# A change to a kernel

A Trainium2 kernel in raw Bass. Each change is traced through the code before it is run; then its result is given, and at the end why.

## The inputs

From the reference program:

~~~python
D_MODEL = 1024
BATCH = 1
SEQ = 512
DEPTH = 1
CHUNK = 64
N_META = 16
Q_BLOCK = 128
HEAD_DIM = 64
ROPE_DIM = HEAD_DIM // 4
ROPE_THETA = 500000.0
SB_HEADS = 8
DSA_HEADS = 8
KV_LATENT = 128
NOPE_DIM = HEAD_DIM - ROPE_DIM
IDX_HEADS = 8
IDX_DIM = 64
TOPK_MAX = 256
N_GROUPS = 4
EXP_PER_GROUP = 8
N_EXPERTS = N_GROUPS * EXP_PER_GROUP
TOP_E = 2
D_EXPERT = 512
EXPERT_BLOCK = 128
NORM_EPS = 1e-6
SB_W = SB_HEADS * HEAD_DIM
DSA_W = DSA_HEADS * HEAD_DIM
SPLITS = (SB_W, SB_W, SB_W, DSA_W, KV_LATENT, ROPE_DIM, IDX_HEADS * IDX_DIM, IDX_DIM, IDX_HEADS, D_MODEL, D_MODEL)
IN_WIDTH = 3 * SB_W + DSA_W + KV_LATENT + ROPE_DIM + IDX_HEADS * IDX_DIM + IDX_DIM + IDX_HEADS + 2 * D_MODEL
D_MIX = D_MODEL
CONV_CH = D_MIX // 2
CONV_GROUPS = 8
CONV_K = 3
N_HEADS = 8
N_KV_HEADS = 2
ATTN_WIDTH = N_HEADS * HEAD_DIM
KV_WIDTH = N_KV_HEADS * HEAD_DIM
IN_WIDTH_2 = 3 * CONV_CH + ATTN_WIDTH + 2 * KV_WIDTH
WINDOW = 128
BLOCK = 128
N_BUCKETS = 32
MAX_DISTANCE = 128
def setup_inputs(seed=0):
    out = dict(first_inputs(seed))
    for name, value in second_inputs(seed + 1).items():
        if name != "x":
            out[name + "_2"] = value
    return out
def setup_inputs(seed=0):
    import zlib
    import numpy as np
    out = dict(_drawn_inputs(seed))
    spreads = {}
    factors = {'b_group': 2.943,
     'b_router': 2.982,
     'q_norm_g_2': 4.786,
     'k_norm_g_2': 4.656,
     'sinks_2': 200.0}
    for name, (base, spread) in spreads.items():
        noise = np.random.default_rng([zlib.crc32(name.encode()), seed]).standard_normal(out[name].shape)
        drawn = base * np.exp(spread * noise) if base else spread * noise
        out[name] = jnp.asarray(drawn.astype(out[name].dtype))
    for name, factor in factors.items():
        out[name] = (out[name] * factor).astype(out[name].dtype)
    return out
~~~

## The kernel

This version passes the check below. Parts that the changes do not touch are left out, as marked.

~~~python
import numpy as np
import concourse.bass as bass
from concourse import mybir
from concourse.alu_op_type import AluOpType as ALU
from contextlib import ExitStack
from functools import partial
F32 = mybir.dt.float32
F32R = mybir.dt.float32r
U32 = mybir.dt.uint32
I32 = mybir.dt.int32
ACT = mybir.ActivationFunctionType
AX = mybir.AxisListType.X
T = 512
META = 16
TK = T + META
EPS = 1e-6
class Steps:
    def __init__(self, sem, by):
        self.sem, self.by, self.n, self.at, self.total = sem, by, 0, {}, None
# ... lines 20 to 28 left out
    def __getitem__(self, name):
        name = name if isinstance(name, tuple) else (name,)
        return self.sem, 1 if self.total is None else self.at[name]
    def now(self):
        return self.sem, self.n
    def end(self):
        return self.sem, 1 if self.total is None else self.total
    def restart(self):
        self.total, self.n = self.n, 0
class Counted:
    def then_inc(self, sem, value):
        return self
    def __call__(self, *args, **kw):
        return self
class Engine:
    def __init__(self, eng, counting):
        self.eng, self.counting, self.seen = eng, counting, {}
    def wait_ge(self, sem, value):
        if value > self.seen.get(id(sem), 0):
            self.seen[id(sem)] = value
            if not self.counting:
                self.eng.wait_ge(sem, value)
    def of(self, method):
        return Counted() if self.counting else method
# ... lines 53 to 63 left out
class Vector(Engine):
    def __init__(self, eng, counting):
# ... lines 66 to 71 left out
        self.match_replace = self.of(eng.match_replace)
        self.tensor_tensor_scan = self.of(eng.tensor_tensor_scan)
        self.tensor_tensor_reduce = self.of(eng.tensor_tensor_reduce)
        self.transpose = self.of(eng.transpose)
class Pool(Engine):
    def __init__(self, eng, counting):
# ... lines 78 to 84 stand in the diff
        super().__init__(eng, counting)
        self.dma_start = self.of(eng.dma_start)
ARENA = 53200
RING = 4096
O_TEMP = 16384
O_XT = 40960
O_CST = 45184
O_WORK = 47360
C_ID, C_ONE, C_NEG, C_TRI, C_UP, C_TRIM, C_SEL, C_M8, C_BLK, C_IOTA, C_SWAP = (
    0, 128, 256, 384, 512, 640, 768, 1008, 1016, 1144, 1272)
C_N = 1400
V_MIX, V_FFN, V_FIN, V_N1, V_N2, V_BADA, V_COND, V_CONV, V_CG, V_AG, V_QG, V_KG = (
    0, 8, 16, 24, 32, 40, 88, 96, 108, 112, 116, 117)
V_N = 118
# ... lines 99 to 101 left out
class Stage:
    def __init__(self, counter, name, engines):
        has = engines.split()
        self.pe = counter(name + "_pe") if "pe" in has else None
        self.ac = counter(name + "_act") if "ac" in has else None
        self.dv = counter(name + "_dve") if "dv" in has else None
        self.po = counter(name + "_pool") if "po" in has else None
    def all(self):
        return [x for x in (self.pe, self.ac, self.dv, self.po) if x is not None]
# ... lines 111 to 113 left out
def build(nc, A, ctx):
    with nc.sbuf_tensor("arena", [128, ARENA], F32) as AR:
        pass
    PS = ctx.enter_context(nc.psum_tensor("psum", [128, 8, 512], F32))
    counters = []
    def counter(name, by=1):
        counters.append(Steps(ctx.enter_context(nc.semaphore(name)), by))
        return counters[-1]
    def dma_counter(name):
        return counter("d_" + name, 16)
    names = {}
    def alias(off, words):
        if (off, words) not in names:
            with ExitStack() as before:
                if off:
                    before.enter_context(nc.sbuf_tensor(f"before_{off}_{words}", [128, off], F32))
                with nc.sbuf_tensor(f"rounded_{off}_{words}", [128, words], F32R) as r:
                    names[off, words] = r
        return names[off, words]
    def parts(tensor, a):
        return tensor[:, :].rearrange("p (s a b) -> p s a b", s=2, a=a)
    def at(off, n):
        return AR[:, off:off + n]
    def at3(off, a, b):
        return AR[:, off:off + a * b].rearrange("p (a b) -> p a b", a=a)
    def wait_all(eng, *stages):
        for stage in stages:
            for made in stage.all():
                eng.wait_ge(*made.end())
    XT = at3(O_XT, 8, TK)
    CST = at(O_CST, C_N)
    VEC = at(O_CST + C_N, V_N)
    SMALL = O_CST + C_N + V_N
    assert SMALL <= O_WORK
    IDENT = CST[:, C_ID:C_ID + 128]
    ONE = CST[:, C_ONE:C_ONE + 128]
# ... lines 150 to 154 left out
    MOD = at(SMALL, 48)
    SC8 = at(SMALL + 140, 8)
    assert SMALL + 148 <= O_WORK
    OW = O_WORK
# ... lines 159 to 162 left out
    KA = at3(o, 4, TK); o += 4 * TK
    QA = at3(o, 4, T); o += 4 * T
    VA = at3(o, 4, T); o += 4 * T
    QLAT = at3(o, 8, T); o_qlat = o; o += 8 * T
    QI = at3(o, 4, T); o_qi = o; o += 4 * T
    KI = at(o, TK); o += TK
# ... lines 169 to 173 left out
    WI = at3(o, 4, 8); o += 32
# ... lines 175 to 181 left out
    YA = at3(o, 4, T); o += 4 * T
    assert o <= O_XT, o
# ... lines 184 to 192 stand in the diff
    T2 = at(OW + 4 * TK, TK)
    QBN = at3(o_qlat, 4, T)
    ZERO = at(o_kmb + 3584, 512)
    assert o_kmb + 4096 <= O_XT
    CAP = 64
    NX = (1024 - 32) // CAP
    ROWS = 32 * CAP + NX * CAP
# ... lines 200 to 207 stand in the diff
        sp.dma_start(out=at(off, src.shape[1] if len(src.shape) == 2 else 4096), in_=src).then_inc(*ring[slot](*name))
    FULL, XONLY = halves(TK), [(0, T)]
    def inputs_sp(sp):
        sp.dma_start(out=MT, in_=A["metaT"]).then_inc(*d_gain())
        sp.dma_start(out=VEC, in_=A["vec"]).then_inc(*d_gain())
        xt = A["xT"].rearrange("(k p) t -> p k t", p=128)
        for i in range(4):
            sp.dma_start(out=XT[:, 2 * i:2 * i + 2, META:TK], in_=xt[:, 2 * i:2 * i + 2, :]).then_inc(*d_columns[i]("x", i))
        sp.dma_start(out=CST, in_=A["cst"]).then_inc(*d_in())
        for p in (0, 1):
            fetch(sp, p, p * RING, A["wp1"][p], "wp1", p)
        sp.dma_start(out=COS, in_=A["cos"]).then_inc(*d_tab())
        sp.dma_start(out=SIN, in_=A["sin"]).then_inc(*d_tab())
        sp.dma_start(out=WUK, in_=A["wukT"]).then_inc(*d_tab())
        sp.dma_start(out=WUV, in_=A["wuv"]).then_inc(*d_tab())
# ... lines 223 to 226 left out
        sp.dma_start(out=ybt[0:128 * n0, :].rearrange("(n p) c -> p n c", p=128),
                     in_=ZERO.unsqueeze(1).to_broadcast([128, n0, 512])).then_inc(*d_zero())
# ... lines 229 to 231 left out
        sp.dma_start(out=xb.rearrange("r (a c) -> (r a) c", a=2)[0:128 * nz, :].rearrange("(n p) c -> p n c", p=128),
                     in_=ZERO.unsqueeze(1).to_broadcast([128, nz, 512])).then_inc(*d_zero())
# ... lines 234 to 238 left out
    N1 = Stage(counter, "norm1", "pe ac dv po")
# ... lines 240 to 243 left out
    def norm1_pe(pe):
        pe.wait_ge(*d_in.end())
        for k in range(8):
            pe.wait_ge(*(N1.dv if k % 2 else N1.ac)["square", k])
            for i, (a, w) in enumerate(FULL):
                pe.matmul(PS[:, 5 + i, 0:w], ONE, SQ[:, k, a:a + w], k == 0, k == 7).then_inc(*N1.pe("sum", k, i))
    def norm1_ac(ac):
# ... lines 251 to 253 left out
        ac.activation(SC8, VEC[:, V_COND:V_COND + 8], ACT.Silu).then_inc(*N1.ac("cond"))
        ac.wait_ge(*N1.po["meta"])
        for k in (0, 2, 4, 6):
            ac.wait_ge(*d_columns[k // 2]["x", k // 2])
            ac.activation(SQ[:, k, :], XT[:, k, :], ACT.Square).then_inc(*N1.ac("square", k))
        for k in range(8):
            ac.activation(u_part(k, 0), XT[:, k, :], ACT.Copy, scale=gain(k)).then_inc(*N1.ac("upper", k))
        ac.wait_ge(*d_in.end())
    def norm1_dv(dv):
        gain = vec_gain(V_MIX)
        dv.wait_ge(*N1.po["meta"])
        for k in (1, 3, 5, 7):
            dv.wait_ge(*d_columns[k // 2]["x", k // 2])
            dv.tensor_tensor(SQ[:, k, :], XT[:, k, :], XT[:, k, :], ALU.mult).then_inc(*N1.dv("square", k))
        for k in range(8):
            dv.wait_ge(*N1.ac["upper", k])
# ... lines 270 to 272 left out
    def mean_dv(dv):
        dv.wait_ge(*N1.pe["sum", 7, 1])
        for i, (a, w) in enumerate(FULL):
            dv.tensor_scalar(RN[:, a:a + w], PS[:, 5 + i, 0:w], 1.0 / 1024, EPS, ALU.mult, ALU.add).then_inc(
                *(N1.dv("mean") if i else N1.dv()))
        dv.wait_ge(*N1.ac["root"])
        dv.reciprocal(RN, RN).then_inc(*N1.dv("scale"))
        dv.wait_ge(*N1.dv["scale"])
    def normed_dv(dv, k):
        dv.scalar_tensor_tensor(UT[:, k, :], XT[:, k, :], vec_gain(V_MIX)(k), RN, ALU.mult, ALU.mult).then_inc(*N1.dv("out", k))
# ... lines 283 to 305 stand in the diff
    RK = at(2 * RING + 3 * 2112 + T, TK)
    assert 2 * RING + 3 * 2112 + T + 2 * TK <= 4 * RING
    def ring2(p):
        return at3((p % 2) * RING, 8, 512)
    def proj_raw(j):
# ... lines 311 to 313 left out
        if j == 16:
            return at3(RING, 8, 136)[:, :, 0:128], ring[1]["wp1s"]
        return ring2(0)[:, :, 128 * (j - 17):128 * (j - 17) + 128], ring[0]["wp1", 5]
    def proj_sp(sp):
        def mod_pieces(a, b):
            for n in range(a, b):
# ... lines 320 to 350 stand in the diff
        for h in range(8):
            p0 = 64 * (h % 2) + 48
            sp.dma_start(out=QI[p0:p0 + 16, h // 2, :], in_=RI[16 * h:16 * h + 16, :]).then_inc(*d_rot())
        sp.dma_start(out=KI[48:64, :], in_=RK[0:16, :]).then_inc(*d_rot())
# ... lines 355 to 368 stand in the diff
            claim(*range(b, b + len(hs)))
            w = parts(WSP1[j % 3], 8)
            for i, (a, n) in enumerate(hs):
                for k in range(8):
                    pe.wait_ge(*N1.dv["lower", k])
# ... lines 374 to 377 left out
            ins.then_inc(*P.pe("chunk", j))
            if j in MOD_AT:
                mod_columns(MOD_AT[j])
        bank[5] = bank[6] = N1.dv["mean"]
# ... lines 382 to 387 left out
        pe.wait_ge(*ring[0]["wp1", 2])
        w = ring2(2)
        pe.wait_ge(*N1.dv["out", 7])
        for j in range(4):
            claim(VA_BANK[j])
            for k in range(8):
# ... lines 394 to 407 stand in the diff
            bank[QB_BANK[j]] = P.dv["qbn", j]
        def swapped(x, name, bs, m, hs, src):
            pe.wait_ge(*x)
            claim(*bs)
            for i, (a, n) in enumerate(hs):
                ins = pe.matmul(PS[0:m, bs[i], 0:n], SWAP[:, 48:64] if m == 16 else SWAP, src[:, a:a + n], True, True)
            ins.then_inc(*P.pe(name))
            for b in bs:
                bank[b] = P.dv[name[:2], "read"]
        project(12, 0, XONLY, META)
        bank[0] = P.dv["rb raw"]
        project(13, 4, FULL, 0)
        bank[4] = bank[5] = P.dv["kr raw"]
        swapped(P.dv["rb raw"], "rb swapped", [1], 128, XONLY, RB)
        project(14, 2, FULL, 0)
        bank[2] = bank[3] = P.dv["ckt"]
# ... lines 424 to 430 stand in the diff
            ins = pe.transpose(PS[:, 0, 128 * i:128 * i + 128], CKT[:, 128 * i:128 * i + 128], IDENT)
        ins.then_inc(*P.pe("ckv", 0))
        bank[0] = P.dv["ckv", 0]
        pe.transpose(PS[0:16, 1, 0:128], CKT[:, 512:528], IDENT).then_inc(*P.pe("ckv", 1))
        bank[1] = P.dv["ckv", 1]
        project(16, 6, XONLY, META)
        bank[6] = P.dv["ri raw"]
# ... lines 438 to 442 left out
        bank[2] = bank[3] = P.dv["rk", "read"]
        claim(0)
        w = at3(RING, 8, 136)
        for i in range(4):
            for k in range(8):
                ins = pe.matmul(PS[:, 0, 8 * i:8 * i + 8], UT[:, k, META + 128 * i:META + 128 * i + 128], w[:, k, 128:136],
# ... lines 449 to 455 stand in the diff
                scores_of(pe, 0)
            project(17 + j, 3 + j, XONLY, META)
            bank[3 + j] = P.dv["qi", j]
        claim(7)
        pe.wait_ge(*S.po["kmb"])
# ... lines 461 to 464 left out
        for x, h in enumerate(LATENT):
            p0 = 64 * (h % 2)
            claim(3 + x % 4)
            pe.matmul(PS[:, 3 + x % 4, :], WUK[p0:p0 + 48, h // 2, :], QBN[p0:p0 + 48, h // 2, :], True, True).then_inc(
# ... lines 469 to 473 left out
    def proj_ac(ac):
        made = [0]
        def ahead(j):
            while made[0] < min(j + 3, CHUNKS):
                i = made[0]
                made[0] += 1
                raw, there = proj_raw(i)
                ac.wait_ge(*there)
# ... lines 482 to 496 stand in the diff
            weights_ac(ac, 0, kt)
        ac.wait_ge(*S.pe["meta"])
        softplus(ac, PS[:, 7, :], EM, "meta soft")
        for x in (0, 2, 4, 6):
            h = LATENT[x]
            ac.wait_ge(*P.pe["qlat", h if h > 3 else 3])
# ... lines 503 to 509 stand in the diff
                i = made[0]
                made[0] += 1
                raw, there = proj_raw(i)
# ... lines 513 to 515 left out
                dv.tensor_tensor(v[:, 1], raw, v[:, 0].bitcast(F32), ALU.subtract).then_inc(*P.dv("split", i))
        def pair(x):
            return x.rearrange("p (a b) -> p a b", a=2)
        def rotate(name, a, b, m, n, base, out):
            nb = len(b.shape) - 1
            dv.wait_ge(*P.dv.now())
            dv.wait_ge(*P.pe[name + " swapped"])
            co, si, t1, t2, ou = (x[0:m, y:y + n] for x, y in ((COS, base), (SIN, base), (T1, 0), (T2, 0), (out, 0)))
            if nb == 2:
                co, si, t1, t2, ou = (pair(x) for x in (co, si, t1, t2, ou))
            dv.tensor_tensor(t1, a, co, ALU.mult).then_inc(*P.dv())
            dv.tensor_tensor(t2, b, si, ALU.mult).then_inc(*P.dv(name, "read"))
# ... lines 528 to 549 stand in the diff
            ahead(j)
            dv.wait_ge(*P.pe["chunk", j])
# ... lines 552 to 569 stand in the diff
        dv.tensor_tensor(VM.rearrange("p (h d) -> p h d", h=8), PS[:, 2, :].rearrange("p (h d) -> p h d", h=8),
                         CST[:, C_M8:C_M8 + 8].unsqueeze(2).to_broadcast([128, 8, 64]), ALU.mult).then_inc(*P.dv("vm"))
        for j in range(4):
# ... lines 573 to 584 stand in the diff
        rotate("rb", RB, PS[:, 1, :], 128, T, META, RB)
# ... lines 586 to 592 stand in the diff
        dv.tensor_tensor(pair(KI), PS[:, 4:6, 0:264], pair(RN), ALU.mult).then_inc(*P.dv("kin"))
        dv.wait_ge(*P.pe["ckv", 0])
        dv.tensor_copy(CKV[:, 0:4, :], PS[:, 0, :].rearrange("p (a b) -> p a b", a=4)).then_inc(*P.dv("ckv", 0))
# ... lines 596 to 614 stand in the diff
                    weights_dv(dv, 0, kt)
# ... lines 616 to 620 left out
        for x in (1, 3, 5, 7):
            h = LATENT[x]
            dv.wait_ge(*P.pe["qlat", h if h > 3 else 3])
# ... lines 624 to 629 stand in the diff
        for h in range(8):
# ... lines 631 to 640 stand in the diff
    OFF = [0, 512, 896, 1152]
    def by_tile(off):
        return [at(off + OFF[kt], NQ[kt]) for kt in range(4)]
    EX = [by_tile(OW + 2560 * i) for i in range(2)]
    PT = [by_tile(OW + 2560 * i + 1280) for i in range(2)]
    EM = EX[1][0]
# ... lines 647 to 661 left out
    def gate_upper(ac, i):
        if i > 2:
            ac.wait_ge(*D.pe["gate", i - 3])
        ac.wait_ge(*ring[(i // 4) % 2]["gates", i // 4])
        for half in range(2):
            ac.activation(GATE_HI[i % 3][half], gate_raw(i, half), ACT.Copy).then_inc(*D.ac("upper", i, half))
# ... lines 668 to 671 left out
                *D.po("lower", i, half))
# ... lines 673 to 691 stand in the diff
        wait_all(sp, P)
        wait_all(sp, S)
    def stick_pe(pe):
        bank = [None] * 8
        def claim(*bs):
            for b in bs:
                if bank[b] is not None:
                    pe.wait_ge(*bank[b])
        def scores(h):
# ... lines 701 to 707 stand in the diff
                scores(h + 1)
            halves_of = (PTH[i], PTL[i])
            for kt in (3, 2, 1, 0):
                pe.wait_ge(*S.dv["lower", h, kt])
                for x in range(2):
                    ins = pe.matmul(region(h, kt, 128 * kt), TRIR, halves_of[x][kt], False, kt == 3 and x == 1)
# ... lines 714 to 717 left out
                for x in AFTER[kt]:
                    bank[3 * i + x % 3 if x < 3 else 3 * i + 1] = S.ac["a", h, x]
            sel = SELR[:, 112 - 16 * h:240 - 16 * h]
# ... lines 721 to 723 left out
            ins.then_inc(*S.pe("sel", h))
# ... lines 725 to 742 stand in the diff
            pe.matmul(PS[:, j, :], VM2[:, 128 * j:128 * j + 128], PM, True, True).then_inc(*S.pe("meta y", j))
        wait_all(pe, S)
    def softplus(ac, z, e, *name):
        ac.activation(e, z, ACT.Abs).then_inc(*S.ac())
        ac.wait_ge(*S.ac.now())
        ac.activation(e, e, ACT.Exp, scale=-1.0).then_inc(*S.ac())
        ac.wait_ge(*S.ac.now())
        ac.activation(e, e, ACT.Ln, bias=1.0).then_inc(*S.ac(*name))
    def weights_ac(ac, h, kt):
# ... lines 752 to 757 left out
        if kt == 3:
            ac.wait_ge(*S.dv["keep", h, 1])
        softplus(ac, region(h, kt, 128 * kt), EX[h % 2][kt], "soft", h, kt)
    def stick_ac(ac):
        for h in range(8):
            for m, kt in enumerate((3, 2, 1, 0)):
# ... lines 764 to 766 left out
                for x in AFTER[kt]:
                    ac.activation(EX[h % 2][x], region(h, x, 128 * x), ACT.Exp).then_inc(*S.ac("a", h, x))
            if h < 7:
                weights_ac(ac, h + 1, 3)
            if h < 4:
                ac.activation(U_HI[h], UT[:, 2 * h:2 * h + 2, META:TK], ACT.Copy).then_inc(*S.ac("u", h))
        ac.wait_ge(*d_zero.end())
        gate_upper(ac, 0)
# ... lines 775 to 795 stand in the diff
            dv.wait_ge(*S.pe["sel", h - 2])
        dv.wait_ge(*S.ac["soft", h, kt])
# ... lines 798 to 804 stand in the diff
    def stick_dv(dv):
        for h in range(8):
            if h < 7:
                for kt in range(4):
# ... lines 809 to 818 stand in the diff
                dv.tensor_tensor(U_LO[y], UT[:, 2 * y:2 * y + 2, META:TK],
                                 U_HI[y].bitcast(F32), ALU.subtract).then_inc(*S.dv("u", y))
# ... lines 821 to 847 stand in the diff
    d_x2 = dma_counter("x_again")
# ... lines 849 to 866 left out
    def sparse_sp(sp):
# ... lines 868 to 873 left out
        sp.dma_start(out=XT[:, :, META:TK], in_=A["xT"].rearrange("(k p) t -> p k t", p=128)).then_inc(*d_x2())
        wait_all(sp, D)
    def sparse_pe(pe):
        bank = [None] * 8
        made = [0]
        def claim(*bs):
            for b in bs:
                if bank[b] is not None:
                    pe.wait_ge(*bank[b])
# ... lines 883 to 894 left out
        def index(n):
            nk, np_, w = keys_of(n)
            for h in range(8):
                j, p0, b = h // 2, 64 * (h % 2), 2 * (h % 2)
# ... lines 899 to 949 left out
        for h in range(8):
            j, p0 = h // 2, 64 * (h % 2)
            if h % 2 == 0:
                claim(j)
            pe.matmul(PS[p0:p0 + 64, j, :], WUV[:, h, :], OLAT[:, h, :], True, True).then_inc(*D.pe("y", h))
        wait_all(pe, D)
    def sparse_ac(ac):
        made = [0]
        def gate():
# ... lines 959 to 961 left out
            ac.activation(GAB[:, 2 * (GATES[i] % 8) + GATES[i] // 8, :], PS[:, 7, :], ACT.Copy).then_inc(*D.ac("gate", i))
# ... lines 963 to 978 left out
        before = None
        for n in range(4):
            nk, _, _ = keys_of(n)
# ... lines 982 to 984 left out
            for g in range(2):
# ... lines 986 to 990 left out
                for k in range(n + 2):
# ... lines 992 to 995 left out
                    ac.activation(PTR[0:m, k, :], PS[0:m, 4 + k % 2, :], ACT.Copy).then_inc(*D.ac("pt", n, g, k))
# ... lines 997 to 1006 left out
    def sparse_dv(dv):
        def view(n, x):
            nk, np_, _ = keys_of(n)
# ... lines 1010 to 1022 left out
        def best(n):
            nk, _, _ = keys_of(n)
# ... lines 1025 to 1040 left out
        for _ in best(0):
            pass
        before = None
# ... lines 1044 to 1075 left out
    def sparse_po(po):
        made = [1]
# ... lines 1078 to 1122 left out
        sp.dma_start(out=WGR[:, :, 0:36], in_=A["wgr"].rearrange("p (k e) -> p k e", k=8)).then_inc(*d_rt())
        sp.dma_start(out=BGR, in_=A["bgr"]).then_inc(*d_rt())
        sp.dma_start(out=SNK, in_=A["snk"]).then_inc(*d_rt())
        sp.dma_start(out=RB8[0:32, :], in_=A["relb"]).then_inc(*d_rt())
        sp.dma_start(out=HOT[0:32, :], in_=A["hot"]).then_inc(*d_rt())
        sp.dma_start(out=GFF, in_=A["gffn"]).then_inc(*d_rt())
# ... lines 1129 to 1177 left out
    def up_ac(ac):
        made = [0]
        def ahead(j):
            while made[0] < min(j + 4, 16):
                i = made[0]
                made[0] += 1
                raw, there, kk = up_raw(i)
# ... lines 1185 to 1210 left out
    def up_dv(dv):
        made = [0]
        def ahead(j):
            while made[0] < min(j + 4, 16):
                i = made[0]
                made[0] += 1
                raw, there, kk = up_raw(i)
# ... lines 1218 to 1318 left out
        sp.dma_start(out=at(off, 4096), in_=A[MATS[i % 3]][i // 3].rearrange(ROWS_IN[i % 3], p=128)).then_inc(
            *ring[s]("expert", i))
# ... lines 1321 to 1367 left out
    def route_ac(ac):
# ... lines 1369 to 1373 left out
        for n in range(4):
            b = (4, 0, 6, 4)[n]
            ac.wait_ge(*R.pe["token", n])
            ac.activation(UTOK[:, n, :].rearrange("p (a b) -> p a b", a=2), PS[:, b:b + 2, :], ACT.Copy,
                          scale=RN4[:, n:n + 1]).then_inc(*R.ac("token", n))
# ... lines 1379 to 1468 left out
        dv.tensor_copy(ROW.bitcast(U32), RF.rearrange("p i n -> p n i")).then_inc(*R.dv("row"))
# ... lines 1470 to 1517 left out
        for kt in range(4):
# ... lines 1519 to 1787 left out
        sp.dma_start(out=rs, in_=RSC).then_inc(*d_bias("rs"))
# ... lines 1789 to 1881 left out
    def final_dv(dv, ahead):
# ... lines 1883 to 1890 left out
        sums = PS[:, 0, 0:8].rearrange("p (n s) -> p s n", s=2)
# ... lines 1892 to 1930 left out
    def splits_ac(ac):
        made = [0]
        def ahead(j):
            while made[0] < min(j, 26):
                i = made[0]
                made[0] += 1
                raw, there = mix_raw(i)
# ... lines 1938 to 1942 left out
    def splits_dv(dv):
        made = [0]
        def ahead(j):
            while made[0] < min(j, 26):
                i = made[0]
                made[0] += 1
                raw, there = mix_raw(i)
# ... lines 1950 to 1959 left out
    def mix_pe(pe):
        final_pe(pe)
        before = [None] * 8
        def claim(b):
            if before[b] is not None:
                pe.wait_ge(*before[b])
# ... lines 1966 to 2016 left out
        def turned(n):
            kc0, _ = width(n)
# ... lines 2019 to 2029 left out
        def values(n):
            kc0, _ = width(n)
# ... lines 2032 to 2088 left out
        before[3] = F.dv["score", 3]
# ... lines 2090 to 2097 left out
        before[0], before[1], before[2], before[6] = F.dv["mean", 3], F.dv["normed", 3], F.dv["normed", 3], F.ac["y square", 3]
# ... lines 2099 to 2116 left out
    def mix_ac(ac):
# ... lines 2118 to 2133 left out
        def exponentials(n):
            kc0, _ = width(n)
# ... lines 2136 to 2141 left out
        def turned(n):
            kc0, _ = width(n)
# ... lines 2144 to 2211 left out
    def mix_dv(dv):
# ... lines 2213 to 2250 left out
        def turned(n):
            kc0, _ = width(n)
# ... lines 2253 to 2345 left out
    hs = nc.dram_tensor("hs", [128, 8, 512], F32, kind="Internal").ap()
    DT, SMALL_T = 320, 64
# ... lines 2348 to 2364 left out
    PX = at3(o, 8, 16); o += 128
    PI = [at3(o + 128 * i, 8, 16) for i in range(4)]; o += 512
    NA, NW = at(o, 512), at(o + 512, 512); o += 1024
    IAB = [at(o + 128 * i, 128) for i in range(2)]; o += 256
# ... lines 2369 to 2373 left out
    IDX = at(o, 128); o += 128
    IDXT = at(o, 128); o += 128
# ... lines 2376 to 2413 left out
        sp.dma_start(out=KEYS, in_=A["keysT"]).then_inc(*d_keys())
# ... lines 2415 to 2417 left out
        sp.dma_start(out=xs, in_=X).then_inc(*d_xs("xs"))
        sp.dma_start(out=hs, in_=H2).then_inc(*d_xs("hs"))
# ... lines 2420 to 2428 left out
        sp.dma_start(out=es[:, 0:6 * DT], in_=at(RING + 2048, 6 * DT)).then_inc(*d_es())
        sp.wait_ge(*Y.ac["out", 7])
        sp.dma_start(out=es[:, 6 * DT:8 * DT], in_=at(0, 2 * DT)).then_inc(*d_es())
# ... lines 2432 to 2508 left out
    def keys_dv(dv):
        def own():
            dv.wait_ge(*K.dv.now())
        def sums(h):
            va, vb = SV[:, :, 2 * h, :], SV[:, :, 2 * h + 1, :]
            own()
            dv.tensor_tensor(CU[:, :, 0:16], va[:, :, 0:1].to_broadcast([128, 4, 16]), vb, ALU.add).then_inc(*K.dv())
            for a0, a1, w, c in ((1, 4, 8, 16), (4, 8, 4, 40)):
                m = a1 - a0
                dv.tensor_tensor(CU[:, :, c:c + m * w].rearrange("p n (a b) -> p n a b", a=m),
                                 va[:, :, a0:a1].unsqueeze(3).to_broadcast([128, 4, m, w]),
                                 vb[:, :, 0:w].unsqueeze(2).to_broadcast([128, 4, m, w]), ALU.add).then_inc(*K.dv())
            dv.tensor_tensor(CU[:, :, 56:64], va[:, :, 8:16], vb[:, :, 0:1].to_broadcast([128, 4, 8]), ALU.add).then_inc(*K.dv())
            return [(CU[:, n, :], CV[:, n, :], TV[:, n, h, :], TI[:, n, h, :]) for n in range(4)]
# ... lines 2523 to 2586 left out
    early = [o]; o += 2 * DT
# ... lines 2588 to 2604 left out
    ROWS_OF = [at(x, 1024) for x in [o, o + 1024] + rows]
# ... lines 2606 to 2630 left out
    def gather_pe(pe):
        def turn(n):
# ... lines 2633 to 2635 left out
            for s in range(3 if n < 3 else 0):
                src = IAB[s] if s < 2 else PX.rearrange("p h k -> p (h k)")
# ... lines 2638 to 2643 left out
        for m in range(3):
            for x4 in range(QUADS_OF[m]):
# ... lines 2646 to 2655 left out
                n, step = chosen_in(q4)
                if step == TURN:
                    turn(n)
    def gather_ac(ac):
# ... lines 2660 to 2677 left out
        for m in range(3):
            for x4 in range(QUADS_OF[m]):
# ... lines 2680 to 2692 left out
                n, step = chosen_in(q4)
# ... lines 2694 to 2700 left out
    def gather_dv(dv):
# ... lines 2702 to 2799 left out
        for _ in choice(0):
# ... lines 2801 to 2803 left out
        for m in range(3):
            for x4 in range(QUADS_OF[m]):
# ... lines 2806 to 2808 left out
                n, step = chosen_in(q4)
# ... lines 2810 to 2819 left out
    def gather_po(po):
# ... lines 2821 to 2835 left out
        for m in range(3):
            for x4 in range(QUADS_OF[m]):
# ... lines 2838 to 2840 left out
                n, step = chosen_in(q4)
# ... lines 2842 to 2852 left out
    FEW, REST, ROUNDS = SMALL_T, 128, 32
# ... lines 2854 to 2862 left out
    ROWS_IN_TURN = []
# ... lines 2864 to 2879 left out
        sp.dma_start(out=at(RAW[c % 3], 2048), in_=A["uT" if kind == "u" else "v"][4 * g + a // 2]).then_inc(*ring[c % 3]("raw", c))
    def g_piece(sp, p):
        sp.dma_start(out=at(GSL[p % 2], 4 * DT), in_=gd[:, p].rearrange("p t r -> p (t r)")).then_inc(*ring[3 + p % 2]("g", p))
    def g_slice(g, a):
        return at(GSL[a // 4], 4 * DT).rearrange("p (t r) -> p t r", r=4)[:, :, a % 4]
    def dense_sp(sp):
# ... lines 2886 to 2896 left out
        sp.dma_start(out=H2R, in_=hs[:, :, 0:DT]).then_inc(*d_hl("h"))
# ... lines 2898 to 2914 left out
        sp.dma_start(out=at(FB, 8 * DT), in_=es).then_inc(*d_first())
# ... lines 2916 to 2921 left out
        sp.dma_start(out=H2S, in_=hs[:, :, DT:512]).then_inc(*d_hrest("rest"))
        sp.dma_start(out=X, in_=xs).then_inc(*d_xl("x"))
        def piece(c):
# ... lines 2925 to 2950 left out
    def dense_po(po):
# ... lines 2952 to 2956 left out
        for i, (kind, k, c) in enumerate(ROWS_IN_TURN):
            if i < len(ROWS_OF) and QUARTER_OF[i]:
                po.wait_ge(*d_gd[0][QUARTER_OF[i]]["g", 2])
            if i >= len(ROWS_OF):
                was, before, _ = ROWS_IN_TURN[i - len(ROWS_OF)]
                po.wait_ge(*(E.pe["round", before] if was == "round" else E.dv[was, before]))
            if kind == "dot":
                src, column = A["u_rows"], IDX[:, k:k + 1]
            elif kind == "few dot":
                src, column = A["u_rows"], IDX2[:, k:k + 1]
            elif kind == "sum":
                src, column = A["v_rows"], IDX2[:, k:k + 1]
            else:
                src, column = A["v_rows"], IDXT[:, 32 * c + k:32 * c + k + 1]
# ... lines 2971 to 3108 left out
    def dense_dv(dv):
# ... lines 3110 to 3133 left out
        for j, (kind, g, a) in enumerate(UNITS):
# ... lines 3135 to 3156 left out
            for k in DOTS.get(j, []):
                row, there = rows_of("dot", k, 0)
# ... lines 3159 to 3161 left out
            for k in FEW_DOTS.get(j, []):
                row, there = rows_of("few dot", k, 0)
# ... lines 3164 to 3166 left out
            for k in SUMS.get(j, []):
                row, there = rows_of("sum", k, 0)
# ... lines 3169 to 3234 left out
def layout(i):
# ... lines 3236 to 3244 left out
    QA, KA, VA, QB, CK, KRP, QI, KI, WI, GA, GB = 0, 512, 1024, 1536, 2048, 2176, 2192, 2704, 2768, 2776, 3800
# ... lines 3246 to 3294 left out
    o["wada"] = tiles(a["w_ada_2"][0], 512)
# ... lines 3296 to 3327 left out
~~~

## The check

Each version is built for the chip and then run in the instruction-level simulator with its race detector on. The run must end, and the outputs must be finite and agree with the reference within bounds. A version can fail by a data race, a semaphore race, a deadlock, NaN or inf, wrong values, a read of memory that it has not written, or a refusal by the build. The simulator fills memory that was never written with NaN and refuses most reads of bytes that still belong to an earlier tile.

## Change 1, to the kernel above

~~~diff
--- before.py
+++ after.py
@@ -78,7 +78,6 @@
         super().__init__(eng, counting)
         self.memset, self.tensor_copy = self.of(eng.memset), self.of(eng.tensor_copy)
         self.tensor_scalar, self.tensor_tensor = self.of(eng.tensor_scalar), self.of(eng.tensor_tensor)
-        self.affine_select = self.of(eng.affine_select)
         self.dma_start, self.indirect_dma_start = self.of(eng.dma_start), self.of(eng.indirect_dma_start)
 class Sync(Engine):
     def __init__(self, eng, counting):
@@ -184,9 +183,9 @@
     SQ = at3(O_TEMP + 8 * TK, 8, TK)
     RN = at(2 * RING + 3 * 2112 + T + TK, TK)
     MT = at3(OW + 3 * TK, 8, META)
-    EARLY = 10
-    MOD_SUM = [at(o_qi + 512 * i, 512) for i in range(2)]
-    MOD_ROW = [at(x, 512) for x in (o_qi + 1024, o_qi + 1536, OW, OW + 5 * TK)]
+    SUM_PLACES, ROW_PLACES = 3, 5
+    MOD_SUM = [at(o_qi + 512 * i, 512) for i in range(SUM_PLACES)]
+    MOD_ROW = [at(x, 512) for x in (o_qi + 1536, OW, OW + 5 * TK, 2 * RING + 3 * 2112, 2 * RING + 3 * 2112 + T)]
     COS = at(OW + TK, TK)
     SIN = at(OW + 2 * TK, TK)
     T1 = at(OW + 3 * TK, TK)
@@ -200,8 +199,8 @@
     xb = nc.dram_tensor("xb", [ROWS, 1024], F32, kind="Internal").ap()
     yb = nc.dram_tensor("yb", [ROWS, 1024], F32, kind="Internal").ap()
     d_in, d_tab, d_zero, d_rot, d_gain = (dma_counter(x) for x in ("in", "tables", "zero", "rotated", "gains"))
-    d_mod_sum = [dma_counter(f"mod_sum{i}") for i in range(2)]
-    d_mod_row = [dma_counter(f"mod_row{i}") for i in range(4)]
+    d_mod_sum = [dma_counter(f"mod_sum{i}") for i in range(SUM_PLACES)]
+    d_mod_row = [dma_counter(f"mod_row{i}") for i in range(ROW_PLACES)]
     d_columns = [dma_counter(f"columns{i}") for i in range(4)]
     ring = [dma_counter(f"ring{i}") for i in range(9)]
     def fetch(sp, slot, off, src, *name):
@@ -283,23 +282,24 @@
     def root_ac(ac):
         ac.wait_ge(*N1.dv["mean"])
         ac.activation(RN, RN, ACT.Sqrt).then_inc(*N1.ac("root"))
-    TRIR, NEGR, SELR = (alias(O_WORK - x, w)[:, :] for x, w in ((496, 128), (368, 128), (240, 240)))
-    assert SMALL + 148 <= O_WORK - 496
+    TRIR, NEGR, SELR, HUGE = (alias(O_WORK - x, w)[:, :] for x, w in ((496, 128), (368, 128), (240, 240), (O_WORK - 2 * RING - 7936, 128)))
+    assert SMALL + 148 <= O_WORK - 496 and 3 * 2112 + T + 2 * TK <= 7936
     def norm1_po(po):
         po.wait_ge(*d_gain.end())
         po.tensor_copy(XT[:, :, 0:META], MT).then_inc(*N1.po("meta"))
         po.wait_ge(*d_in.end())
         po.tensor_copy(TRIR, TRI).then_inc(*N1.po())
         po.tensor_copy(NEGR, NEG).then_inc(*N1.po())
+        po.tensor_scalar(HUGE, IDENT, 2.0 ** 100, None, ALU.mult).then_inc(*N1.po())
         po.tensor_copy(SELR, CST[:, C_SEL:C_SEL + 240]).then_inc(*N1.po("constants"))
-    P = Stage(counter, "proj", "pe ac dv")
+    P = Stage(counter, "proj", "pe ac dv po")
     WSP1 = [alias(o_qlat + 4 * T, 2048), alias(o_kmb, 2048), alias(OW + 6 * TK, 2048)]
     SWAP = CST[:, C_SWAP:C_SWAP + 128]
     CHUNKS = 21
     LATENT = (4, 5, 6, 7, 0, 1, 2, 3)
     KA_BANK, QA_BANK, VA_BANK, QB_BANK = (0, 2, 4, 0), (6, 2, 3, 4), (5, 0, 1, 6), (3, 4, 5, 1)
-    MOD_AT = {5: 0, 7: 1, 8: 6, 10: 7, 12: 8, 15: 9}
-    MOD_STEPS = {1: 2, 2: 2, 3: 2, 4: 4, 5: 4, 6: 4, 7: 4, 8: 4, 9: 4, 10: 4, 11: 4, 12: 4, 13: 4}
+    MOD_AT = {2: 0, 4: 1, 6: 2, 7: 3, 8: 6, 10: 7, 12: 8, 13: 9, 15: 10, 16: 11}
+    MOD_STEPS = [5] * 16 + [0] * 5
     UR = at3(OW + 3 * TK, 8, 128)
     VM = at(OW + 6 * TK + 2048, T)
     RI = at(2 * RING + 3 * 2112, T)
@@ -320,31 +320,30 @@
                 c, k = n // 8, n % 8
                 src = A["wada"][c][:, 512 * k:512 * k + 512]
                 if k == 0:
-                    if c > 1:
-                        sp.wait_ge(*P.pe["mod", c - 2])
-                    sp.dma_start(out=MOD_SUM[c % 2], in_=src).then_inc(*d_mod_sum[c % 2]("piece", c))
+                    if c >= SUM_PLACES:
+                        sp.wait_ge(*P.pe["mod", c - SUM_PLACES])
+                    sp.dma_start(out=MOD_SUM[c % SUM_PLACES], in_=src).then_inc(*d_mod_sum[c % SUM_PLACES]("piece", c))
                 else:
                     x = 7 * c + k - 1
-                    if x > 3:
-                        sp.wait_ge(*P.dv["mod", (x - 4) // 7, (x - 4) % 7 + 1])
-                    sp.dma_start(out=MOD_ROW[x % 4], in_=src).then_inc(*d_mod_row[x % 4]("piece", x))
-        mod_pieces(0, 5)
+                    if x >= ROW_PLACES:
+                        sp.wait_ge(*P.po["mod", (x - ROW_PLACES) // 7, (x - ROW_PLACES) % 7 + 1])
+                    sp.dma_start(out=MOD_ROW[x % ROW_PLACES], in_=src).then_inc(*d_mod_row[x % ROW_PLACES]("piece", x))
+        mod_pieces(0, 8)
         sp.wait_ge(*P.dv["split", 3])
         fetch(sp, 0, 0, A["wp1"][2], "wp1", 2)
-        mod_pieces(5, 13)
+        mod_pieces(8, 28)
         sp.wait_ge(*P.dv["split", 7])
         fetch(sp, 1, RING, A["wp1"][3], "wp1", 3)
-        mod_pieces(13, 58)
+        mod_pieces(28, 58)
         sp.wait_ge(*P.pe["vm"])
         fetch(sp, 0, 0, A["wp1"][4], "wp1", 4)
-        mod_pieces(58, 62)
+        mod_pieces(58, 70)
         sp.wait_ge(*P.dv["split", 11])
         fetch(sp, 1, RING, A["wp1s"], "wp1s")
-        mod_pieces(62, 8 * EARLY)
+        mod_pieces(70, 90)
         sp.wait_ge(*P.dv["split", 15])
         fetch(sp, 0, 0, A["wp1"][5], "wp1", 5)
-        sp.wait_ge(*P.pe["chunk", 20])
-        fetch(sp, 2, 2 * RING, A["wada"][10], "wada", 10)
+        mod_pieces(90, 96)
         sp.wait_ge(*P.dv["kin"])
         sp.wait_ge(*P.dv["rk"])
         sp.wait_ge(*P.dv["qi", 3])
@@ -355,14 +354,15 @@
         sp.dma_start(out=KI[112:128, :], in_=RK[0:16, :]).then_inc(*d_rot())
     def proj_pe(pe):
         bank = [None] * 8
+        pe.wait_ge(*N1.po["constants"])
         def claim(*bs):
             for b in bs:
                 if bank[b] is not None:
                     pe.wait_ge(*bank[b])
         def mod_columns(c):
-            pe.wait_ge(*P.dv["mod", c, 7])
+            pe.wait_ge(*P.po["mod", c, 7])
             for k in range(4):
-                ins = pe.matmul(PS[:, 7, 4 * c + k:4 * c + k + 1], MOD_SUM[c % 2][:, 128 * k:128 * k + 128], ONE[:, 0:1], True, True)
+                ins = pe.matmul(PS[:, 7, 4 * c + k:4 * c + k + 1], MOD_SUM[c % SUM_PLACES][:, 128 * k:128 * k + 128], ONE[:, 0:1], True, True)
             ins.then_inc(*P.pe("mod", c))
         def project(j, b, hs, base):
             pe.wait_ge(*P.dv["split", j])
@@ -394,14 +394,13 @@
                 ins = pe.matmul(PS[:, VA_BANK[j], :], UT[:, k, META + 128 * j:META + 128 * j + 128], w[:, k, :], k == 0, k == 7)
             ins.then_inc(*P.pe("va", j))
             bank[VA_BANK[j]] = (P.dv if j % 2 else P.ac)["va", j]
-            if j:
-                mod_columns(1 + j)
+            if j in (1, 3):
+                mod_columns(4 + j // 2)
         pe.wait_ge(*P.dv["ur"])
         claim(2)
         for k in range(8):
             ins = pe.matmul(PS[:, 2, :], UR[:, k, :], w[:, k, :], k == 0, k == 7)
         ins.then_inc(*P.pe("vm"))
-        mod_columns(5)
         bank[2] = P.dv["vm"]
         for j in range(4):
             project(8 + j, QB_BANK[j], XONLY, META)
@@ -424,7 +423,7 @@
         swapped(P.dv["kr raw"], "kr swapped", [0, 1], 128, FULL, KR)
         project(15, 4, FULL, 0)
         bank[4] = bank[5] = P.dv["kin"]
-        bank[7] = P.dv["mod early"]
+        bank[7] = P.dv["mod"]
         pe.wait_ge(*P.dv["ckt"])
         claim(0, 1)
         for i in range(4):
@@ -449,7 +448,7 @@
                                 k == 0, k == 7)
         ins.then_inc(*P.pe("wi"))
         bank[0] = P.dv["wi"]
-        swapped(P.dv["ri raw"], "ri swapped", [7], 128, XONLY, RI)
+        swapped(P.dv["ri raw"], "ri swapped", [1], 128, XONLY, RI)
         for j in range(4):
             if j == 3:
                 claim(0, 1, 2)
@@ -482,15 +481,32 @@
                 if i >= 3:
                     ac.wait_ge(*P.pe["chunk", i - 3])
                 ac.activation(parts(WSP1[i % 3], 8)[:, 0], raw, ACT.Copy).then_inc(*P.ac("split", i))
+        done = [0]
+        def mod_steps(count):
+            for n in range(done[0], done[0] + count):
+                c, k = n // 8, n % 8
+                x = 7 * c + k - 1
+                if k == 0:
+                    row, piece = MOD_SUM[c % SUM_PLACES], d_mod_sum[c % SUM_PLACES]["piece", c]
+                else:
+                    row, piece = MOD_ROW[x % ROW_PLACES], d_mod_row[x % ROW_PLACES]["piece", x]
+                ac.wait_ge(*piece)
+                ac.activation(row, row, ACT.Copy, scale=SC8[:, k:k + 1]).then_inc(*P.ac("scaled", c, k))
+            done[0] += count
         ahead(0)
         root_ac(ac)
+        ac.wait_ge(*N1.ac["cond"])
         for j in range(8):
             ahead(j)
+            mod_steps(MOD_STEPS[j])
         for j in (0, 2):
             ac.wait_ge(*P.pe["va", j])
             ac.activation(VA[:, j, :], PS[:, VA_BANK[j], :], ACT.Copy).then_inc(*P.ac("va", j))
+            mod_steps(8)
         for j in range(8, CHUNKS):
             ahead(j)
+            mod_steps(MOD_STEPS[j])
+        assert done[0] == 96
         ac.preload_act_table_set("natural_log_exp_and_others")
         ac.wait_ge(*P.dv["ri"])
         for kt in range(4):
@@ -503,7 +519,6 @@
             ac.activation(QLAT[:, h, :], PS[:, 3 + x % 4, :], ACT.Copy).then_inc(*P.ac("qlat", h))
         wait_all(ac, P)
     def proj_dv(dv):
-        step[0] = 0
         made = [0]
         def ahead(j):
             while made[0] < min(j + 3, CHUNKS):
@@ -528,22 +543,6 @@
             dv.wait_ge(*P.dv[name, "read"])
             dv.tensor_tensor(ou, t1, t2, ALU.add).then_inc(*P.dv(name))
         RX = RN[:, META:TK]
-        done = [0]
-        def mod_steps(count):
-            for _ in range(min(count, 8 * EARLY - done[0])):
-                c, k = done[0] // 8, done[0] % 8
-                done[0] += 1
-                total = MOD_SUM[c % 2]
-                if k == 0:
-                    dv.wait_ge(*d_mod_sum[c % 2]["piece", c])
-                    dv.tensor_scalar(total, total, SC8[:, 0:1], None, ALU.mult).then_inc(*P.dv("mod", c, 0))
-                else:
-                    x = 7 * c + k - 1
-                    dv.wait_ge(*d_mod_row[x % 4]["piece", x])
-                    dv.wait_ge(*P.dv["mod", c, k - 1])
-                    dv.scalar_tensor_tensor(total, MOD_ROW[x % 4], SC8[:, k:k + 1], total, ALU.mult, ALU.add).then_inc(
-                        *P.dv("mod", c, k))
-        dv.wait_ge(*N1.ac["cond"])
         ahead(0)
         mean_dv(dv)
         for j in range(4):
@@ -552,18 +551,14 @@
             dv.tensor_tensor(pair(KA[:, j, :]), PS[:, KA_BANK[j]:KA_BANK[j] + 2, 0:264], pair(RN), ALU.mult).then_inc(*P.dv("ka", j))
             normed_dv(dv, 2 * j)
             normed_dv(dv, 2 * j + 1)
-            mod_steps(MOD_STEPS.get(j, 0))
         for j in range(4):
             ahead(4 + j)
             dv.wait_ge(*P.pe["chunk", 4 + j])
             dv.scalar_tensor_tensor(QA[:, j, :], PS[:, QA_BANK[j], :], 0.125, RX, ALU.mult, ALU.mult).then_inc(*P.dv("qa", j))
-            mod_steps(MOD_STEPS[4 + j])
         dv.wait_ge(*N1.dv["out", 7])
-        mod_steps(8)
         for j in (1, 3):
             dv.wait_ge(*P.pe["va", j])
             dv.tensor_copy(VA[:, j, :], PS[:, VA_BANK[j], :]).then_inc(*P.dv("va", j))
-            mod_steps(16 if j == 1 else 6)
         dv.tensor_copy(UR.rearrange("p k (r m) -> p k r m", r=8),
                        UT[:, :, 0:META].unsqueeze(2).to_broadcast([128, 8, 8, META])).then_inc(*P.dv("ur"))
         dv.wait_ge(*P.pe["vm"])
@@ -573,12 +568,10 @@
             ahead(8 + j)
             dv.wait_ge(*P.pe["chunk", 8 + j])
             dv.scalar_tensor_tensor(QBN[:, j, :], PS[:, QB_BANK[j], :], 0.125, RX, ALU.mult, ALU.mult).then_inc(*P.dv("qbn", j))
-            mod_steps(MOD_STEPS[8 + j])
         dv.wait_ge(*d_tab.end())
         ahead(12)
         dv.wait_ge(*P.pe["chunk", 12])
         dv.scalar_tensor_tensor(RB, PS[:, 0, :], 0.125, RX, ALU.mult, ALU.mult).then_inc(*P.dv("rb raw"))
-        mod_steps(MOD_STEPS[12])
         ahead(13)
         dv.wait_ge(*P.pe["chunk", 13])
         dv.tensor_tensor(pair(KR), PS[:, 4:6, 0:264], pair(RN), ALU.mult).then_inc(*P.dv("kr raw"))
@@ -586,7 +579,6 @@
         ahead(14)
         dv.wait_ge(*P.pe["chunk", 14])
         dv.tensor_tensor(pair(CKT), PS[:, 2:4, 0:264], pair(RN), ALU.mult).then_inc(*P.dv("ckt"))
-        mod_steps(80)
         rotate("kr", pair(KR), PS[:, 0:2, 0:264], 128, TK, 0, KR)
         ahead(15)
         dv.wait_ge(*P.pe["chunk", 15])
@@ -596,19 +588,21 @@
         dv.wait_ge(*P.pe["ckv", 1])
         dv.tensor_copy(CKV[0:16, 4, :], PS[0:16, 1, 0:128]).then_inc(*P.dv("ckv", 1))
         ahead(16)
-        dv.wait_ge(*P.pe["mod", 9])
-        dv.tensor_tensor(MOD[:, 0:40], PS[:, 7, 0:40], VEC[:, V_BADA:V_BADA + 40], ALU.add).then_inc(*P.dv("mod early"))
         dv.wait_ge(*P.pe["chunk", 16])
         dv.tensor_tensor(RI, PS[:, 6, :], RX, ALU.mult).then_inc(*P.dv("ri raw"))
         rotate("rk", PS[0:16, 2:4, 0:264], PS[0:16, 4:6, 0:264], 16, TK, 0, RK)
         dv.wait_ge(*P.pe["wi"])
         dv.tensor_copy(WI, PS[:, 0, 0:32].rearrange("p (a b) -> p a b", a=4)).then_inc(*P.dv("wi"))
         ahead(17)
-        rotate("ri", RI, PS[:, 7, :], 128, T, META, RI)
+        rotate("ri", RI, PS[:, 1, :], 128, T, META, RI)
         for j in range(4):
             ahead(17 + j)
             dv.wait_ge(*P.pe["chunk", 17 + j])
+            if j < SUM_PLACES:
+                dv.wait_ge(*P.pe["mod", 9 + j])
             dv.tensor_tensor(QI[:, j, :], PS[:, 3 + j, :], RX, ALU.mult).then_inc(*P.dv("qi", j))
+            if j == 2:
+                dv.tensor_tensor(MOD, PS[:, 7, 0:48], VEC[:, V_BADA:V_BADA + 48], ALU.add).then_inc(*P.dv("mod"))
             if j == 2:
                 dv.tensor_copy(VM2, VM).then_inc(*P.dv("vm2"))
                 for kt in range(4):
@@ -624,6 +618,13 @@
             dv.tensor_copy(QLAT[:, h, :], PS[:, 3 + x % 4, :]).then_inc(*P.dv("qlat", h))
         wait_all(dv, P)
     def proj_po(po):
+        for c in range(12):
+            total = MOD_SUM[c % SUM_PLACES]
+            for k in range(1, 8):
+                po.wait_ge(*P.ac["scaled", c, k])
+                if k > 1:
+                    po.wait_ge(*P.po["mod", c, k - 1])
+                po.tensor_tensor(total, total, MOD_ROW[(7 * c + k - 1) % ROW_PLACES], ALU.add).then_inc(*P.po("mod", c, k))
         po.wait_ge(*P.pe["chunk", 19])
         po.memset(KMB, 0.0).then_inc(*S.po("zero"))
         po.wait_ge(*S.po["zero"])
@@ -631,10 +632,6 @@
             p0 = 64 * (h % 2)
             ins = po.tensor_copy(KMB[p0:p0 + 64, h // 2, 16 * h:16 * h + 16], KA[p0:p0 + 64, h // 2, 0:META])
         ins.then_inc(*S.po("kmb"))
-        po.wait_ge(*S.po["kmb"])
-        for kt in range(4):
-            po.wait_ge(*S.dv["keep", 0, kt])
-            strict(po, PT[0][kt][:, 0:128], "keep", 0, kt)
         wait_all(po, P)
     S = Stage(counter, "stick", "pe ac dv po")
     NQ = [T - 128 * kt for kt in range(4)]
@@ -673,19 +670,17 @@
     def region(h, kt, a):
         i = h % 2
         return PS[:, 3 * i + 1, 0:128] if kt == 3 else PS[:, 3 * i + kt, a:T]
-    def late_sum(c):
-        return at3(c % 4 * RING, 8, 512)
     def scores_of(pe, h):
         j, p0 = h // 2, 64 * (h % 2)
         for kt in range(4):
             c = META + 128 * kt
-            pe.matmul(region(h, kt, 128 * kt), KA[p0:p0 + 64, j, c:c + 128], QA[p0:p0 + 64, j, 128 * kt:T],
-                      kt < 3, False).then_inc(*S.pe("z", h, kt))
+            z = region(h, kt, 128 * kt)
+            pe.matmul(z, KA[p0:p0 + 64, j, c:c + 128], QA[p0:p0 + 64, j, 128 * kt:T], kt < 3, False)
+            pe.matmul(z[:, 0:128], HUGE, TRIR, False, False).then_inc(*S.pe("z", h, kt))
     def stick_sp(sp):
         sp.wait_ge(*P.dv["split", 20])
         fetch(sp, 0, 0, A["wp1"][6], "gates", 0)
         sp.wait_ge(*d_rot.end())
-        fetch(sp, 3, 3 * RING, A["wada"][11], "wada", 11)
         zeros_sp(sp)
         sp.wait_ge(*S.pe["sel", 7])
         fetch(sp, 1, RING, A["wp1"][7], "gates", 1)
@@ -701,7 +696,6 @@
             i = h % 2
             claim(3 * i, 3 * i + 1, 3 * i + 2)
             scores_of(pe, h)
-        pe.wait_ge(*N1.po["constants"])
         for h in range(8):
             i, j, p0 = h % 2, h // 2, 64 * (h % 2)
             if h < 7:
@@ -725,18 +719,11 @@
             if h % 2 == 0:
                 claim(6)
             for kt in range(4):
-                pe.wait_ge(*S.po["a", h, kt])
+                pe.wait_ge(*S.ac["a", h, kt])
                 ins = pe.matmul(PS[p0:p0 + 64, 6, 128 * kt:T], VA[:, kt, 64 * h:64 * h + 64], EX[i][kt], kt == 0, kt == 3)
             ins.then_inc(*S.pe("y", h))
             if h % 2 == 1:
                 bank[6] = S.dv["ya", j]
-        claim(5)
-        for c in (10, 11):
-            pe.wait_ge(*S.dv["ada", c, 7])
-            for k in range(4):
-                ins = pe.matmul(PS[:, 5, 4 * (c - 10) + k:4 * (c - 10) + k + 1], late_sum(c)[:, 0, 128 * k:128 * k + 128],
-                                ONE[:, 0:1], True, True)
-        ins.then_inc(*S.pe("ada"))
         pe.wait_ge(*S.ac["meta a"])
         for j in range(4):
             claim(j)
@@ -775,21 +762,6 @@
         ac.wait_ge(*S.pe["sel", 7])
         ac.activation(PM, PS[:, 7, :], ACT.Exp).then_inc(*S.ac("meta a"))
         wait_all(ac, S)
-    step = [0]
-    def sums(dv, count):
-        for _ in range(count):
-            c, k = 10 + step[0] // 8, step[0] % 8
-            if c == 12:
-                return
-            step[0] += 1
-            w = late_sum(c)
-            if k == 0:
-                dv.wait_ge(*ring[c % 4]["wada", c])
-                dv.tensor_scalar(w[:, 0, :], w[:, 0, :], SC8[:, 0:1], None, ALU.mult).then_inc(*S.dv("ada", c, 0))
-            else:
-                dv.wait_ge(*S.dv["ada", c, k - 1])
-                dv.scalar_tensor_tensor(w[:, 0, :], w[:, k, :], SC8[:, k:k + 1], w[:, 0, :], ALU.mult, ALU.add).then_inc(
-                    *S.dv("ada", c, k))
     def weights_dv(dv, h, kt):
         if h > 1 and kt == 0:
             dv.wait_ge(*S.pe["y", h - 2])
@@ -798,7 +770,7 @@
         dv.scalar_tensor_tensor(PT[h % 2][kt], region(h, kt, 128 * kt), 0.0, EX[h % 2][kt], ALU.max, ALU.add).then_inc(
             *S.dv("keep", h, kt))
     def parts_dv(dv, h, kt):
-        dv.wait_ge(*S.po["keep", h, kt])
+        dv.wait_ge(*S.dv["keep", h, kt])
         dv.tensor_copy(PTH[h % 2][kt], PT[h % 2][kt]).then_inc(*S.dv("upper", h, kt))
         dv.wait_ge(*S.dv["upper", h, kt])
         dv.tensor_tensor(PTL[h % 2][kt], PT[h % 2][kt], PTH[h % 2][kt].bitcast(F32), ALU.subtract).then_inc(*S.dv("lower", h, kt))
@@ -809,10 +781,7 @@
                     weights_dv(dv, h + 1, kt)
                     if kt:
                         parts_dv(dv, h + 1, kt - 1)
-                    if h > 1 and kt < 3:
-                        sums(dv, 1)
                 parts_dv(dv, h + 1, 3)
-                sums(dv, 1)
             if h in (1, 2, 3, 4):
                 y = h - 1
                 dv.wait_ge(*S.ac["u", y])
@@ -821,27 +790,14 @@
             if h % 2 == 1:
                 dv.wait_ge(*S.pe["y", h])
                 dv.tensor_copy(YA[:, h // 2, :], PS[:, 6, :]).then_inc(*S.dv("ya", h // 2))
-        dv.wait_ge(*S.pe["ada"])
-        dv.tensor_tensor(MOD[:, 40:48], PS[:, 5, 0:8], VEC[:, V_BADA + 40:V_BADA + 48], ALU.add).then_inc(*S.dv("mod"))
         for j in range(4):
             dv.wait_ge(*S.pe["meta y", j])
             dv.wait_ge(*S.dv["ya", j])
             dv.tensor_tensor(YA[:, j, :], YA[:, j, :], PS[:, j, :], ALU.add).then_inc(*S.dv("y", j))
         wait_all(dv, S)
-    def strict(po, x, *name):
-        po.affine_select(out=x, in_=x, pattern=[[1, 128]], compare_op=ALU.is_gt, fill=0.0,
-                         base=0, channel_multiplier=-1).then_inc(*S.po(*name))
     def stick_po(po):
         po.wait_ge(*P.pe["chunk", 20])
         po.memset(ZERO, 0.0).then_inc(*S.po("zeros"))
-        for h in range(8):
-            for made, x in (("keep", 0), ("keep", 1), ("a", 2), ("keep", 2), ("a", 3), ("a", 1), ("a", 0), ("keep", 3)):
-                if made == "a":
-                    po.wait_ge(*S.ac["a", h, x])
-                    strict(po, EX[h % 2][x][:, 0:128], "a", h, x)
-                elif h < 7:
-                    po.wait_ge(*S.dv["keep", h + 1, x])
-                    strict(po, PT[(h + 1) % 2][x][:, 0:128], "keep", h + 1, x)
         gate_lower(po, 0)
         wait_all(po, S)
     D = Stage(counter, "sparse", "pe ac dv po")
~~~

### Trace

1. The diff, in order.
- `Pool` loses `affine_select`.
- `MOD_SUM` has three places at `o_qi`. `MOD_ROW` has five, adding 2*RING+3*2112 and 2*RING+3*2112+T.
- `d_mod_sum` and `d_mod_row` have three and five counters.
- `HUGE`, a 128-word F32R alias, is written by Pool in `norm1_po`.
- `P` gains a Pool counter. `MOD_AT` and `MOD_STEPS` now cover all 12 column groups.
- `proj_sp` streams 96 pieces and drops the wada 10 fetch.
- `proj_pe` waits for "constants" at its start, waits on `P.po` in `mod_columns`, moves "ri swapped" from bank 7 to 1, and sets `bank[7]` to `P.dv["mod"]`.
- ScalarE scales pieces in place. Pool adds them. VectorE loses `mod_steps` and the "mod early" sum, and writes all 48 columns of `MOD` at `j == 2`.
- The stick stage masks with a `HUGE` matmul instead of Pool selects. The late sums and the wada 11 fetch go.

2. Is `HUGE` placed safely? O_WORK - x = 2*4096+7936 = 16128, so it covers words 16128 to 16255. RN starts at 8192+6336+512+528 = 15568 and ends at 16096. O_TEMP is 16384. It overlaps none of these. `proj_pe` waits for `N1.po["constants"]`, which follows the HUGE write on Pool, and the first use is `scores_of(pe, 0)`. The former fetch into slot 3 is removed, so it cannot overwrite it. Closed on the printed lines.

3. Does the mask have the right meaning? `matmul(z[:, 0:128], HUGE, TRIR, False, False)` gives 2^100 times TRIR[k,q]. The cumulative use `matmul(region, TRIR, halves)` subtracts later keys, so TRIR should be -1 for p ≥ k; the table itself is left out. Then entries with k ≥ q become about -2^100. Softplus makes Abs large, Exp 0, Ln 0, and `max` gives 0; the final Exp gives 0. This equals the removed strict selects on both PT and EX. The bits of those columns were set by the preceding z matmul, and the Trainium skill's PSUM page says a matmul without `first_mm` then adds. The z signal is now on the second matmul, and matmuls complete in order. Finite and closed.

4. Are the removed Pool waits replaced? `parts_dv` waits for `S.dv["keep"]`, the writer of PT. The y matmul waits for `S.ac["a"]`, the writer of EX. Both producers are the sole writers now.

5. Can the piece stream lock up? ScalarE counts 40 steps for j 0..7, 16 in the two va turns, 40 for j 8..15: 96, as asserted. First: step 8 needs piece 8, which SP issues after split 3; ScalarE makes split 3 in `ahead(1)`, ahead of steps 5 to 9. Middle: piece 40 waits for pe mod 2 (after chunk 6, needs steps to 23), step 40 comes after va 0; mod 3 needs step 31, already among the first 40. At va 1 mod 4 needs step 39; at va 3 mod 5 needs step 47. Pieces 58 on follow vm, and step 58 is at j=8, past ScalarE's va work. Last: pieces 90 to 95 follow split 15, made at `ahead(12)`; step 90 is at j=14. Mod 10 after chunk 15 needs step 87, and split 18 needs chunk 15, which does not need steps 91 to 95. No cycle.

6. Are sum and row places reused in order? The sum piece c waits for pe mod c-3. Row piece x waits for the Pool add of x-5. Pool waits for `scaled` c,k, whose counter also covers k-1, and waits for its own preceding add. Within the stream this holds. The counters per place have one DMA in flight each.

7. Who else uses the new row places? `MOD_ROW[3]` = words 14528 to 15039. `RI = at(2 * RING + 3 * 2112, T)` is the same 512 words. `MOD_ROW[4]` = 15040 to 15551 lies in RK (15040 to 15567). The last users: group c=11 has x = 77 to 83. x=78 and x=83 fall on place 3 (k=2 and k=7), x=79 on place 4 (k=3).

8. What orders Pool's read of x=83, the add signalled as `P.po("mod", 11, 7)`, before the RI write? The write is `dv.tensor_tensor(RI, PS[:, 6, :], RX, ALU.mult)` after `dv.wait_ge(*P.pe["chunk", 16])`. In `project`, `ins.then_inc(*P.pe("chunk", j))` comes first and `mod_columns(MOD_AT[j])` afterwards; with 16: 11 the wait for `P.po["mod", 11, 7]` is issued after chunk 16 has been signalled. Before chunk 16, PE has only waited for `P.po["mod", 10, 7]`, in chunk 15's call. So chunk 16 carries no news of group 11.

9. Could another VectorE wait carry it? `ahead(16)` makes split 18, whose second half reads what ScalarE wrote; ScalarE's split 18 follows scaled step 95. That orders the DMA of piece 95 and the in-place scaling before RI, but not the Pool add, which only begins once scaled 11,7 is signalled. The removed `dv.wait_ge(*P.pe["mod", 9])` stood just before the chunk 16 wait, and nothing replaces it there; `P.pe["mod", 9 + j]` is waited for only later, in the QI loop. `P.po` is waited on only by SP's pieces, `mod_columns`, Pool itself and the final waits. The stage's Pool counter is new, so unchanged hidden lines do not name it. SP's last piece waits only for mod 11,2. The read by Pool and the write by VectorE are unordered.

10. Is RK exposed likewise? The rk rotation waits for "rk swapped", whose matmul lines are left out but use RN-scaled data after project 16 by position; in that order PE has passed `mod_columns(11)`. RK appears covered.

11. QI? QI[0..2] are preceded by waits for pe mod 9, 10, 11; QI[3] overlies `MOD_ROW[0]` and comes after the mod 11 wait. Covered. "ri swapped" on bank 1 claims `P.dv["ckv", 1]`, and `claim(0, 1, 2)` at j=3 waits for its read. Bank 7 is claimed after `P.dv["mod"]`, which itself needs only earlier PE work. Covered. `MOD` spans 48 words, SC8 starts at SMALL+140, so no overlap.

12. Weighing: the mask, stream and banks hold. The RI write against Pool's last add in `MOD_ROW[3]` lacks any semaphore path on every schedule: the Pool add starts after the last scaling, and VectorE may be just behind on split 18. The race detector should report this before any value matters; wrong values of the last `MOD` group would be the secondary effect. The forecast is a data race.

Verdict before the run: it fails with a data race (chance of passing: 10 in 100).

### Result

The version failed with a data race.

~~~text
RaceCondition: Single-core race (core 0)
READ(arena) without proper synchronization with prior op WRITE(arena) which is DVE instruction #71, but this READ is only synchronized with DVE instructions through #56.
Prior Instruction I-18308 : DVE TensorTensor wait:S[proj_pe]>=37 out=[dt.float32@arena_set+14528:[[53200, 128], [1, 512]]] in=[dt.float32@psum_set+3072:[[4096, 128], [1, 512]], dt.float32@arena_set+15584:[[53200, 128], [1, 512]]] op=AluOpType.mult  update:S[proj_dve]++1
Current Instruction I-23416 :  PL TensorTensor wait:S[proj_pool]>=83 out=[dt.float32@arena_set+31936:[[53200, 128], [1, 512]]] in=[dt.float32@arena_set+31936:[[53200, 128], [1, 512]], dt.float32@arena_set+14528:[[53200, 128], [1, 512]]] op=AluOpType.add  update:S[proj_pool]++1
~~~

## Trying a fix

Steps 7 to 9 found it: DVE I-18308 is the `RI` write at arena 14528, Pool I-23416 the `P.po("mod", 11, 7)` add reading `MOD_ROW[3]` there. VectorE needs that Pool signal before `RI`. Waiting there also covers `RK` over `MOD_ROW[4]`, and later writers behind it.

~~~diff
--- before.py
+++ after.py
@@ -589,4 +589,5 @@
         dv.tensor_copy(CKV[0:16, 4, :], PS[0:16, 1, 0:128]).then_inc(*P.dv("ckv", 1))
         ahead(16)
+        dv.wait_ge(*P.po["mod", 11, 7])
         dv.wait_ge(*P.pe["chunk", 16])
         dv.tensor_tensor(RI, PS[:, 6, :], RX, ALU.mult).then_inc(*P.dv("ri raw"))
~~~

The wait names the last Pool add, so every read of the row places precedes the `RI` write. It should not lock up: steps 91 to 95 on ScalarE need pieces behind VectorE's split 15 and ScalarE's split 17 after chunk 14, all earlier than this wait. No semaphore or space is added. The remaining risk is a second race that the first one hid, in the left-out stick or mask lines; a pass is likely. Chance of passing: 84 in 100.

The patched version passed the check.

The run confirms that the build accepts the added wait and that neither a deadlock nor a hidden race appears in the simulator; the patched version was not run on a chip. The patch cures the fault, because VectorE waits for the completion of the last reader. It gives up the overlap of the `RI` multiply with the last Pool adds and keeps the whole change.

## Why change 1 failed

The deciding rule comes from the code and the message: nothing orders the reader before the writer. The Trainium skill's overview says that the engines run in parallel and synchronize only through semaphores, so a chip can also add `RI` values into the last modulation group. The size of that damage was not run. Before change 1 no `MOD_ROW` place lay at word 14528.

The trace in hindsight. The forecast was right, and steps 7 and 8 decided it.

Step 1 overstates `MOD_AT` and `MOD_STEPS`: `MOD_AT` names ten of the twelve groups and `MOD_STEPS` gives 80 of the 96 steps. Groups 4 and 5 and the other 16 steps are handled in the va loops, as step 5 counts.

Step 5 names ScalarE's split 3, but SP waits for `P.dv["split", 3]`, which VectorE makes in its own `ahead(1)`. The step is also false in "split 15, made at `ahead(12)`": the loop runs to `min(j + 3, CHUNKS)`, so `ahead(12)` ends at split 14 and `ahead(13)` makes split 15. Its conclusion of no cycle stands in both cases.

Step 3's table and step 10's "rk swapped" order rested on left-out lines. The patched version keeps the mask, stream and bank moves and passed, which settles step 3's doubt for the simulator. The added wait also precedes the `RK` write, so step 10's order no longer rests on those lines.

To carry over. When a rotating buffer gains a place, list every later tenant of those words and check that its first write is ordered after the last reader, by a wait of its own or through a chain of other waits. A signal raised by an engine just before that engine waits for the reader does not carry the order.
